# A change to a kernel

A Trainium2 kernel in Tile. Each change is traced through the code before it is run; then its result is given, and at the end why.

## The inputs

From the reference program:

~~~python
D_MODEL = 1024
BATCH = 1
SEQ = 256
DEPTH = 1
D_MIX = 2 * D_MODEL
D_SSD = D_MIX // 2
D_SC = D_MIX - D_SSD
SSD_HEADDIM = 64
SSD_HEADS = D_SSD // SSD_HEADDIM
SSD_GROUPS = 4
SSD_HPG = SSD_HEADS // SSD_GROUPS
SSD_STATE = 128
SSD_CONV = 4
D_XBC = D_SSD + 2 * SSD_GROUPS * SSD_STATE
CHUNK = 128
SC_GROUPS = 16
SC_CONV = 3
N_META = 16
META_PAD = CHUNK - N_META
IN_COLS = D_SSD + D_XBC + SSD_HEADS + 3 * D_SC
N_EXPERT_GROUPS = 4
EXPERTS_PER_GROUP = 4
N_EXPERTS = N_EXPERT_GROUPS * EXPERTS_PER_GROUP
TOP_K = 2
D_EXPERT = 512
EPS = 1e-6
kernel_name = "hymba_ssd_shortconv_hier_moe_block"
_drawn_inputs = setup_inputs
def setup_inputs(seed: int = 0) -> dict:
    key = jax.random.key(seed)
    ks = jax.random.split(key, 24)
    f32 = jnp.float32
    nrm = lambda k, shp, s: (jax.random.normal(k, shp, f32) * s)
    dt0 = jnp.exp(jax.random.uniform(ks[6], (DEPTH, SSD_HEADS), f32, np.log(1e-3), np.log(1e-1)))
    return {
        "x": jax.random.normal(ks[0], (BATCH, SEQ, D_MODEL), f32),
        "meta_tokens": nrm(ks[1], (N_META, D_MODEL), 1.0),
        "norm_mix": 1.0 + nrm(ks[2], (DEPTH, D_MODEL), 0.02),
        "w_in": nrm(ks[3], (DEPTH, D_MODEL, IN_COLS), D_MODEL ** -0.5),
        "ssd_conv_w": nrm(ks[4], (DEPTH, SSD_CONV, D_XBC), SSD_CONV ** -0.5),
        "ssd_conv_b": nrm(ks[5], (DEPTH, D_XBC), 0.02),
        "dt_bias": dt0 + jnp.log(-jnp.expm1(-dt0)),
        "A_log": jnp.log(jax.random.uniform(ks[7], (DEPTH, SSD_HEADS), f32, 1.0, 16.0)),
        "D_skip": 1.0 + nrm(ks[8], (DEPTH, SSD_HEADS), 0.1),
        "ssd_norm": 1.0 + nrm(ks[9], (DEPTH, D_SSD), 0.02),
        "sc_conv_w": nrm(ks[10], (DEPTH, SC_CONV, D_SC), SC_CONV ** -0.5),
        "sc_norm": 1.0 + nrm(ks[11], (DEPTH, D_SC), 0.02),
        "w_out": nrm(ks[12], (DEPTH, D_MIX, D_MODEL), D_MIX ** -0.5),
        "norm_ffn": 1.0 + nrm(ks[13], (DEPTH, D_MODEL), 0.02),
        "router_group_w": nrm(ks[14], (DEPTH, D_MODEL, N_EXPERT_GROUPS), D_MODEL ** -0.5),
        "router_group_b": nrm(ks[15], (DEPTH, N_EXPERT_GROUPS), 0.01),
        "router_expert_w": nrm(ks[16], (DEPTH, D_MODEL, N_EXPERTS), D_MODEL ** -0.5),
        "router_expert_b": nrm(ks[17], (DEPTH, N_EXPERTS), 0.01),
        "expert_w_gate": nrm(ks[18], (DEPTH, N_EXPERTS, D_MODEL, D_EXPERT), D_MODEL ** -0.5),
        "expert_w_up": nrm(ks[19], (DEPTH, N_EXPERTS, D_MODEL, D_EXPERT), D_MODEL ** -0.5),
        "expert_w_down": nrm(ks[20], (DEPTH, N_EXPERTS, D_EXPERT, D_MODEL), D_EXPERT ** -0.5),
        "norm_final": 1.0 + nrm(ks[21], (D_MODEL,), 0.02),
    }
def setup_inputs(seed=0):
    import zlib
    import numpy as np
    out = dict(_drawn_inputs(seed))
    spreads = {}
    factors = {'ssd_conv_b': 2.734,
     'ssd_norm': 2.791,
     'sc_norm': 4.348,
     'norm_ffn': 3.066,
     'router_group_b': 64.0,
     'router_expert_b': 6.744,
     'norm_final': 7.586}
    for name, (base, spread) in spreads.items():
        noise = np.random.default_rng([zlib.crc32(name.encode()), seed]).standard_normal(out[name].shape)
        drawn = base * np.exp(spread * noise) if base else spread * noise
        out[name] = __import__('jax').numpy.asarray(drawn.astype(out[name].dtype))
    for name, factor in factors.items():
        out[name] = (out[name] * factor).astype(out[name].dtype)
    return out
~~~

## The kernel

This version passes the check below. Parts that the changes do not touch are left out, as marked.

~~~python
import concourse.bass as bass
import concourse.tile as tile
from concourse import mybir
from concourse._compat import with_exitstack
from contextlib import ExitStack, nullcontext
F32 = mybir.dt.float32
F32R = mybir.dt.float32r
BF = mybir.dt.bfloat16
I32 = mybir.dt.int32
AF = mybir.ActivationFunctionType
OP = mybir.AluOpType
AX = mybir.AxisListType
PSUM = bass.MemoryType.PSUM
DRAM = bass.MemoryType.DRAM
L, NM, S, D = 272, 16, 256, 1024
KT = 8
# ... lines 17 to 22 stand in the diff
def raw(ap, offset, dims):
    return bass.AP(tensor=ap.tensor, offset=ap.offset + offset, ap=dims)
@with_exitstack
def body(ctx, tc, x, meta_tokens, norm_mix, w_in, ssd_conv_w, ssd_conv_b, dt_bias, A_log, D_skip,
         ssd_norm, sc_conv_w, sc_norm, w_out, norm_ffn, router_group_w, router_group_b,
# ... lines 28 to 30 left out
    V, A, G, T = nc.vector, nc.scalar, nc.gpsimd, nc.tensor
    ctx.enter_context(tc.manual_schedule())
    cp = ctx.enter_context(tc.tile_pool(name="consts", bufs=1))
    ps = ctx.enter_context(tc.tile_pool(name="psum", bufs=2, space=PSUM))
    dr = ctx.enter_context(tc.tile_pool(name="dram", bufs=1, space=DRAM))
    ring = ctx.enter_context(tc.tile_pool(name="ring", bufs=RING))
    def dump(name, ap):
        if dbg is not None and name in dbg:
            nc.sync.dma_start(dbg[name], ap)
    def slot(name, pool=None):
        return (pool or ring).tile([128, 2048], F32, name=name, tag="S")
    def bank(tag, name):
        return ps.tile([128, 512], F32, name=name, tag=tag, bufs=2)
    acc = [[ps.tile([128, 512], F32, name="acc%d%d" % (b, n), bufs=1) for n in range(2)] for b in range(2)]
    CH = [("B", 2048), ("C", 2560), ("xs0", 1024), ("xs1", 1536), ("z0", 0), ("z1", 512),
          ("c0", 4112), ("h0", 5136), ("b0", 3088), ("c1", 4624), ("h1", 5648), ("b1", 3600)]
    NIN = 2 * len(CH)
    NW = NIN + 8
    stream, home = {}, {}
    nload = [0, 0]
    between = []
    def load(n, pool=None):
        for j in range(nload[0], min(nload[0] + n, NW + 96)):
            nload[0] += 1
            if pool is None:
# ... lines 56 to 58 left out
            if j < NIN:
                w = w.rearrange("p (k c) -> p k c", k=KT)
                q = 2 if j == 0 else 1
                for i in range(q):
                    nc.sync.dma_start(w[:, :, i * (256 // q):(i + 1) * (256 // q)],
                                      raw(w_in, CH[j // 2][1] + 256 * (j % 2) + i * (256 // q),
                                          [[6160, 128], [128 * 6160, KT], [1, 256 // q]]))
                    for a in between[:3]:
                        nc.sync.dma_start(*a)
                    del between[:3]
            elif j < NW:
                w = w.rearrange("p (k c) -> p k c", k=2)
                nc.sync.dma_start(w, raw(w_out, (j - NIN) * 256 * D, [[D, 128], [128 * D, 2], [1, D]]))
            else:
                pair, r = divmod(j - NW, 12)
# ... lines 74 to 81 stand in the diff
    idt = cp.tile([128, 128], F32, name="idt")
    eps = cp.tile([128, 1], F32, name="eps")
    sl = cp.tile([128, CAP], F32, name="sl")
    gf = cp.tile([128, KT], F32, name="gf")
    rk = cp.tile([128, 2, NE], F32, name="rk")
    comb = cp.tile([128, 2, NE], F32, name="comb")
    fcol = cp.tile([128, KT], F32, name="fcol")
# ... lines 89 to 92 left out
    up = eu.enter_context(tc.tile_pool(name="upool", bufs=1, side="right"))
    es = ExitStack()
    bp = es.enter_context(tc.tile_pool(name="bconsts", bufs=1))
    wk = es.enter_context(tc.tile_pool(name="bwork", bufs=2))
    def small(name, cols=L):
        return wk.tile([128, L], F32, name=name, tag="s", bufs=3)[:, :cols]
    v = {}
    xt = slot("xt").rearrange("p (b d) -> p b d", b=2)
    sA = slot("sA")
    gmix = sA[:, 0:1024]
    mt, gmt, mu, blocks = (sA[:, 1024 + 128 * i:1152 + 128 * i] for i in range(4))
# ... lines 104 to 110 stand in the diff
    mask = sC[:, 1088:1488]
    upper, nupper, below = (sC[:, 1488 + 128 * i:1616 + 128 * i] for i in range(3))
    zero = sC[:, 1968:1969]
    wer = st[:, 896:1024].rearrange("p (k c) -> p k c", k=KT)
    wgr = sC[:, 1872:1904].rearrange("p (k c) -> p k c", k=KT)
    nc.sync.dma_start(mt, raw(meta_tokens, 0, [[128, 128], [1, 128]]))
    for b in range(2):
        for n in range(2):
            nc.sync.dma_start(xt[:, b, 512 * n:512 * n + 512], raw(x, 128 * D * b + 512 * n, [[D, 128], [1, 512]]))
        if b == 0:
# ... lines 121 to 127 stand in the diff
    norms = bp.tile([128, 8], F32, name="norms")
    row = lambda p, n: raw(p, 0, [[128, n], [1, 128]])
# ... lines 130 to 136 stand in the diff
                (wer, raw(router_expert_w, 0, [[16, 128], [2048, KT], [1, 16]])),
                (rbias[:, 0:4], raw(router_group_b, 0, [[0, 128], [1, 4]])),
                (rbias[:, 4:20], raw(router_expert_b, 0, [[0, 128], [1, 16]]))]
    load(6)
    G.iota(jp, pattern=[[1, 128]], base=0, channel_multiplier=-1, allow_small_or_imprecise_dtypes=True)
    V.memset(eps, EPS)
    V.tensor_scalar(idt, jp, 0.0, None, op0=OP.is_equal)
    warm = bp.tile([128, 1], F32, name="warm")
    A.activation(warm, eps, AF.Sqrt)
    G.iota(half[:2], pattern=[[1, 128]], base=64, channel_multiplier=-64, allow_small_or_imprecise_dtypes=True)
    G.iota(mask[:, 0:256], pattern=[[1, 256]], base=16, channel_multiplier=-1, allow_small_or_imprecise_dtypes=True)
    G.iota(mask[:, 256:400], pattern=[[1, 144]], base=0, channel_multiplier=-1, allow_small_or_imprecise_dtypes=True)
    lowm = bp.tile([128, 4, 4], F32, name="lowm")
    G.iota(lowm, pattern=[[1, 4], [-1, 4]], base=0, channel_multiplier=0, allow_small_or_imprecise_dtypes=True)
    V.memset(zero, 0.0)
    onesb = bp.tile([128, 128], BF, name="onesb")
# ... lines 153 to 155 left out
    f0 = slot("f0").bitcast(F32R)
    G.iota(sl, pattern=[[1, CAP]], base=-1024, channel_multiplier=0, allow_small_or_imprecise_dtypes=True)
    mean = bp.tile([128, 2, 32], F32, name="mean")
    V.memset(mean[:, 0], 1.0 / 256)
    V.memset(mean[:, 1], 0.0)
    V.memset(mean[0:64, 1, 0:16], 1.0 / 64)
    V.memset(mean[64:128, 1, 16:32], 1.0 / 64)
    V.tensor_scalar(upper, jp, 0.0, None, op0=OP.is_ge)
    V.tensor_scalar(nupper, jp, 0.0, -1.0, op0=OP.is_ge, op1=OP.mult)
    V.tensor_scalar(below, jp, 0.0, None, op0=OP.is_lt)
    sup = bp.tile([128, 128], BF, name="sup")
    V.tensor_scalar(sup, jp, 0.0, None, op0=OP.is_gt)
    uh = up.tile([128, KT, L], F32R, name="uh")
    ul = up.tile([128, KT, L], F32R, name="ul")
    un, rr = {}, {}
# ... lines 171 to 177 left out
        rr[b] = r = norms[:, b:b + 1]
# ... lines 179 to 186 left out
        A.activation(mu, mt, AF.Square, accum_out=norms[:, 2:3])
# ... lines 188 to 192 left out
        V.scalar_tensor_tensor(mu, mt, r, gmt, op0=OP.mult, op1=OP.mult)
# ... lines 194 to 201 left out
    def x_part(b, n, c0=0, c1=512):
        T.matmul(acc[b][n][:, c0:c1], idt, xt[:, b, 512 * n + c0:512 * n + c1], start=(c0 == 0), stop=False,
                 skip_group_check=True)
    def u_turn(b, q):
        t0 = NM + 128 * b
        p = bank(("pj", "m")[q], "up").rearrange("p (k t) -> p k t", k=4)
        for i in range(4):
            k = 4 * q + i
            T.transpose(p[:, i], un[b][:, k * 128:(k + 1) * 128], idt)
        A.activation(uh[:, 4 * q:4 * q + 4, t0:t0 + 128], p, AF.Copy)
        return p
    def u_low(b, q, p):
        t0 = NM + 128 * b
        V.tensor_tensor(ul[:, 4 * q:4 * q + 4, t0:t0 + 128], p,
                        uh[:, 4 * q:4 * q + 4, t0:t0 + 128].bitcast(F32), op=OP.subtract)
    units = [("dt", 0, 0, 0)]
    for j, (name, _) in enumerate(CH):
        t0 = {"B": 0, "C": 12, "x": 0, "z": NM, "c": 14, "h": 14, "b": NM}[name[0]]
        units += [(name, 2 * j + c // 2, c, t0) for c in range(4)]
    NU = len(units)
    units += [("o", NIN + k // 2, k, 0) for k in range(16)]
    at = {(u[0], u[2]): i for i, u in enumerate(units)}
    parts = {}
    def split_hi(i):
        if i >= len(units) or i in parts:
            return
        name, j, c, _ = units[i]
# ... lines 229 to 241 stand in the diff
            A.activation(parts[i][3], yt(c), AF.Copy)
    def split_lo(i):
        if i >= len(units):
# ... lines 245 to 252 stand in the diff
            V.tensor_tensor(yl, yt(c), yh.bitcast(F32), op=OP.subtract)
    def project(i):
# ... lines 255 to 265 stand in the diff
        for st_, mv in ((yh, wh), (yl, wh), (yh, wl)):
# ... lines 267 to 281 stand in the diff
        V.scalar_tensor_tensor(ab, at_, -1.0, at_, op0=OP.mult, op1=OP.max)
        A.activation(ee, ab, AF.Exp, scale=-1.0)
    def dt_softplus(n):
        hp = ab
        if n == 0:
            V.tensor_scalar(s2, ee, 2.0, None, op0=OP.add)
# ... lines 288 to 290 left out
            V.tensor_scalar(hp, zz, 1.0 / 17, None, op0=OP.mult)
        else:
            for c in ((15, 13, 11, 9), (7, 5, 3))[n - 1]:
                V.scalar_tensor_tensor(hp, hp, 1.0 / c, zz, op0=OP.add, op1=OP.mult)
    def dt_last():
        hp, dtt, dA = ab, v["dtt"], v["dA"]
        V.scalar_tensor_tensor(hp, hp, 1.0, s2, op0=OP.add, op1=OP.mult)
        V.tensor_scalar(at_, at_, 0.0, None, op0=OP.max)
        V.scalar_tensor_tensor(dtt.rearrange("p b h -> p (b h)"), hp, 2.0, at_, op0=OP.mult, op1=OP.add)
        V.scalar_tensor_tensor(dA, dtt, -1.0, ea[:, None, :].to_broadcast([128, 3, 16]), op0=OP.mult, op1=OP.mult)
    def dt_sums():
        dtt, dA = v["dtt"], v["dA"]
        kp = bank("m", "kp")
# ... lines 304 to 312 left out
        aT = wk.tile([128, 512], F32, name="r", tag="r")[:16, :S]
# ... lines 314 to 316 left out
        adr = dr.tile([16, S], F32, name="adr")
        nc.sync.dma_start(adr, aT)
        for a in range(2):
            v["abc", a] = slot("abc%d" % a).rearrange("p (h q) -> p h q", h=8)
            nc.sync.dma_start(v["abc", a], raw(adr, 8 * S * a, [[0, 128], [S, 8], [1, S]]))
        dump("dtt", dtt)
        dump("aT", aT)
    dcol = bp.tile([128, 8], F32, name="dcol")
    col = bp.tile([128, 128], F32, name="col")
# ... lines 326 to 331 stand in the diff
    gssd = col[:, 104:112]
    gsc = col[:, 112:120]
    gfr = col[:, 120:128]
    def columns():
        prp = bank("m", "prp")
        T.transpose(prp[:, :128], pr, idt)
        V.tensor_copy(col, prp[:, :128])
        A.activation(ea, alog, AF.Exp)
        V.tensor_scalar(mask, mask, 0.0, None, op0=OP.is_ge)
# ... lines 341 to 343 left out
        V.tensor_mul(half[:2], half[:2], half2[:2])
    def columns4():
        dkp = bank("m", "dkp")
        T.matmul(dkp[:, :8], half[:2], dsk, start=True, stop=True)
# ... lines 348 to 357 stand in the diff
        V.memset(wr[:, :, 20:32], 0.0)
        V.tensor_scalar(lowm, lowm, 0.0, 2e-38, op0=OP.is_le, op1=OP.mult)
    def xs_(t):
        return v["xs", t // 4][:, t % 4]
# ... lines 362 to 364 left out
    def cb_part(g):
        Ct, cbm = v["Ct"], v["cbm"]
        p = bank("m", "cbp")
# ... lines 368 to 372 left out
    def xdt_part(t):
        dtt = v["dtt"]
        p = bank("m", "xT").rearrange("p (b f) -> p b f", b=4)
        for b in range(2):
            T.transpose(p[:, b], xs_(t)[:, 128 * b:128 * (b + 1)], idt)
        T.transpose(p[:16, 2], xs_(t)[:, 256:272], idt)
        f = slice(128 * t, 128 * (t + 1))
        V.tensor_tensor(v["xdt"][:, 0:2, f].rearrange("p b (h d) -> p b h d", h=2),
                        p[:, 0:2].rearrange("p b (h d) -> p b h d", h=2),
                        dtt[:, 0:2, 2 * t:2 * t + 2][:, :, :, None].to_broadcast([128, 2, 2, 64]), op=OP.mult)
# ... lines 383 to 390 left out
        V.tensor_scalar(seg2, seg2, 0.0, None, op0=OP.min)
        A.activation(seg2, seg2, AF.Exp)
    def decay(g):
        seg = v["seg", g % 2]
# ... lines 395 to 402 left out
    def decay_cb(g):
        seg, seg2, cbm = v["seg", g % 2], v["seg2"], v["cbm"]
# ... lines 405 to 407 left out
    def y_part(g):
        seg, seg2, xdt, xdt2 = v["seg", g % 2], v["seg2"], v["xdt"], v["xdt2"]
        yp = bank("m", "yp").rearrange("p (t q) -> p t q", t=2)
        for tt in range(2):
            t = 2 * g + tt
            for w in range(3):
                for hf in range(2):
                    i = 2 * tt + hf
                    o = yp[64 * hf:64 * hf + 64, tt]
                    f = slice(128 * t + 64 * hf, 128 * t + 64 * hf + 64)
                    tpos = (0, 64 * hf)
                    if w == 0:
                        T.matmul(o, xdt[:, 0, f], seg[:, i, 0:256], start=True, stop=False, tile_position=tpos)
                    elif w == 1:
                        T.matmul(o[:, 112:256], xdt[:, 1, f], seg[:, i, 256:400], start=False, stop=False,
                                 tile_position=tpos)
                    else:
                        T.matmul(o[:, 240:256], xdt2[:, f], seg2[:, 4 * g + i], start=False, stop=True,
                                 tile_position=tpos)
        for tt in range(2):
            t = 2 * g + tt
            V.scalar_tensor_tensor(yt(t), xs_(t)[:, NM:], dcol[:, t:t + 1], yp[:, tt], op0=OP.mult, op1=OP.add)
    def z_silu():
        zs = v["zs"]
        for hf in range(2):
            A.activation(zs[:, 4 * hf:4 * hf + 4], zs[:, 4 * hf:4 * hf + 4], AF.Silu)
    def y_gate(hf):
# ... lines 435 to 458 stand in the diff
            V.scalar_tensor_tensor(y, y, gcol[:, c:c + 1], q, op0=OP.mult, op1=OP.mult)
# ... lines 460 to 466 stand in the diff
            n, o = L - f, f - t0
            s = small("cv", n)
            A.activation(s, p[:, o:o + n], AF.Identity, bias=cb[:, ft:ft + 1], scale=cw[:, 3, ft:ft + 1])
            for sh in (1, 2, 3):
                lo = max(0, sh - o)
                V.scalar_tensor_tensor(s[:, lo:], p[:, o - sh + lo:o - sh + n], cw[:, 3 - sh, ft:ft + 1],
                                       s[:, lo:], op0=OP.mult, op1=OP.add)
            rr["cv", i] = s
        elif name[0] == "z":
            A.activation(v["zs"][:, 4 * int(name[1]) + c], p, AF.Copy)
        elif name[0] == "c":
            A.activation(cc[:, c], p, AF.Copy)
# ... lines 479 to 484 left out
    def second(i):
        name, j, c, t0 = units[i]
        if name[0] in "BCx":
            dst = Bt[:, c] if name == "B" else v["Ct"][:, c] if name == "C" else xs_(4 * int(name[-1]) + c)
            A.activation(dst, rr.pop(("cv", i)), AF.Silu)
        elif name[0] == "h":
            t = 4 * int(name[1]) + c
            y = yt(8 + t)
            A.activation(y, cc[:, c, 2:258], AF.Copy, scale=scw[:, 2, t:t + 1])
# ... lines 494 to 498 left out
    def before(name, c, f, *a):
        pre.setdefault(at[name, c] if isinstance(name, str) else name, []).append((f, a))
    B, C, X0, Z = at["B", 0], at["C", 0], at["xs0", 0], at["z0", 0]
    before(B, 0, columns)
    before(B + 1, 0, dt_turn)
    for n in range(3):
        before(C + 1 + n, 0, dt_softplus, n)
    before(C + 4, 0, dt_last)
    before(C + 5, 0, dt_sums)
    before(X0, 0, columns2)
    before(X0 + 1, 0, columns3)
    before(X0 + 2, 0, columns4)
    before(X0 + 3, 0, columns5)
    for g in range(4):
        before(C + 3 + g, 0, cb_part, g)
    for t in range(8):
        before(X0 + 3 + t, 0, xdt_part, t)
    before(Z + 1, 0, decay2)
    for g in range(4):
        s_ = Z + 1 + 3 * g
        before(s_, 0, decay, g)
        before(s_ + 1, 0, decay_exp, g)
        before(s_ + 2, 0, decay_cb, g)
        before(s_ + 3, 0, y_part, g)
    before(Z + 13, 0, z_silu)
    before(Z + 14, 0, y_gate, 0)
# ... lines 525 to 536 stand in the diff
    END = len(units)
# ... lines 538 to 545 stand in the diff
        for first_, _, *a in HELD:
            if first_ == i and a:
                w = slot("h%d" % len(v))
                v[a[0]] = w if len(a) == 1 else w[:, 0:a[1] * a[2]].rearrange("p (a b) -> p a b", a=a[1])
        if i == C:
# ... lines 551 to 557 left out
    def fill(i):
        used = lambda k: min((k + 1) // 2, NW)
        left = lambda k: RING - sum(h[0] <= k <= h[1] for h in HELD) + used(k)
        load(max(0, min(left(k) for k in range(i + 1, END + 1)) - nload[1]))
    V.tensor_reduce(ends, idt.rearrange("p (t k) -> p t k", k=KT), axis=AX.X, op=OP.add)
    V.tensor_copy(blocks.rearrange("p (t k) -> p t k", k=KT), ends[:, :, None].to_broadcast([128, NM, KT]))
# ... lines 564 to 569 stand in the diff
    u_squares(0)
    u_root(0)
    m_scale()
    x_part(0, 1, 0, 256)
    mp = m_turn()
# ... lines 575 to 594 left out
    for i, (name, j, c, t0) in enumerate(units):
# ... lines 596 to 629 left out
    hT, turned_ = {}, {}
# ... lines 631 to 636 left out
    last = [NU + 14, NU + 15]
    def h_copy(b, n, c0=0, c1=512):
# ... lines 639 to 667 left out
    def scores(b):
        V.scalar_tensor_tensor(lg[:, b], (rp, hq)[b][:, 0:20], rs[:, b:b + 1], rbias, op0=OP.mult, op1=OP.add)
    def places(b, step):
        if step == 0:
            l5 = lg[:, b].rearrange("p (s i) -> p s i", i=4)
            gt[b] = small("gt", 80).rearrange("p (s i j) -> p s i j", i=4, j=4)
            V.tensor_tensor(gt[b], l5[:, :, None, :].to_broadcast([128, 5, 4, 4]),
                            l5[:, :, :, None].to_broadcast([128, 5, 4, 4]), op=OP.subtract)
        elif step == 1:
            V.tensor_tensor(gt[b], gt[b], lowm[:, None].to_broadcast([128, 5, 4, 4]), op=OP.is_ge)
        elif step == 2:
            V.tensor_reduce(cnt[:, b], gt[b], axis=AX.X, op=OP.add)
        else:
            V.scalar_tensor_tensor(mem[:, b].rearrange("p (g i) -> p g i", g=4), cnt[:, b, 1:5], 1.5,
                                   cnt[:, b, 0][:, :, None].to_broadcast([128, 4, 4]), op0=OP.is_lt, op1=OP.is_gt)
    def ranks(b):
# ... lines 684 to 687 left out
        V.scalar_tensor_tensor(rk[:, b], mem[:, b], -1024.0, p, op0=OP.mult, op1=OP.add)
    def pick(P, pair, b):
        V.tensor_tensor(P[:, b], sl[:, None].to_broadcast([128, 2, CAP]),
                        rk[:, b, 2 * pair:2 * pair + 2][:, :, None].to_broadcast([128, 2, CAP]), op=OP.is_equal)
    def gather(b, q, p, i0=0, i1=4):
        for i in range(i0, i1):
# ... lines 694 to 702 stand in the diff
        h_copy(0, n)
    for n in range(2):
        h_squares(0, n)
    h_first(0)
    for i in last:
# ... lines 708 to 716 left out
    out_product(last[0], 1, (1,))
    load(1)
    out_product(last[1], 1, (1,))
# ... lines 720 to 740 left out
    V.reciprocal(rs[:, 1:2], rs[:, 1:2])
    places(0, 3)
    h_scale(0)
    h_scale(1)
# ... lines 745 to 762 stand in the diff
        T.matmul(rp[0:1, 96:112], onesb[:, 0:1], mem[:, b], start=(b == 0), stop=(b == 1))
    most = cp.tile([1, 1], F32, name="most")
    mosti = cp.tile([1, 1], I32, name="mosti")
    V.tensor_reduce(most, rp[0:1, 96:112], axis=AX.X, op=OP.max)
    V.tensor_copy(mosti, most)
    for q in range(2):
        gather(1, q, xp[q])
    es.close()
    wk = ctx.enter_context(tc.tile_pool(name="dwork", bufs=1, reuse_waits="tile"))
    free = []
    dump("hh", hh)
    def refill(n):
        for i in range(n):
            if nload[0] < NW + 96:
                load(1, free.pop(0))
    def weights(tm):
# ... lines 779 to 782 left out
        V.tensor_reduce(mx, l10, axis=AX.X, op=OP.max)
        V.tensor_tensor(ex, l10, mx[:, :, None].to_broadcast([128, 10, 4]), op=OP.subtract)
        A.activation(ex, ex, AF.Exp)
        V.tensor_scalar(top, cnt, 1.5, None, op0=OP.is_lt)
        V.memset(top[:, :, 0], 1.0)
        V.tensor_tensor(ex, ex, top.rearrange("p b s i -> p (b s) i"), op=OP.mult)
# ... lines 789 to 803 left out
    def back(P, cm):
# ... lines 805 to 807 left out
        for s in range(2):
            for b in range(2):
                T.matmul(p[64 * s:64 * s + 64, 256:259], P[:, b, s], cm[:, b, s], start=(b == 0), stop=(b == 1),
                         tile_position=(0, 64 * s))
        PT = wk.tile([128, S], F32R, name="PT", tag="PT")
        ws = wk.tile([128, 1], F32, name="ws", tag="ws")
        A.activation(PT, p[:, 0:256], AF.Copy)
        V.tensor_reduce(ws, p[:, 256:259], axis=AX.X, op=OP.add)
        return PT, ws
    def half_product(o, X, w, k, c, first_, last_):
        for s in range(2):
            T.matmul(o[64 * s:64 * s + 64], X[:, 128 * k + 64 * s:128 * k + 64 * s + 64], w[:, s, c],
                     start=first_, stop=last_, tile_position=(0, 64 * s))
    def turned(hb, hd=None):
        hbk = hb.rearrange("p (m k) -> p k m", k=4)
        p = bank("m", "hbp")
        for k in range(4):
            T.transpose(p[:, 128 * k:128 * (k + 1)], hbk[:, k], idt)
        if hd is None:
            hd = wk.tile([128, 512], F32, name="hd", tag="Yl")
        V.tensor_copy(hd, p)
        return hd
    def weighed(y, ws, Y=None):
        Yh, Yl = Y or [wk.tile([128, 512], F32R, name=n, tag=n) for n in ("Yh", "Yl")]
        A.activation(Yh, y, AF.Copy, scale=ws)
        V.scalar_tensor_tensor(Yl, y, ws, Yh.bitcast(F32), op0=OP.mult, op1=OP.subtract)
        return Yh, Yl
    def scatter(b, n, PT, Y, stop=False):
# ... lines 836 to 843 stand in the diff
                      p.rearrange("p (k m) -> p k m", k=4))
    def w_of(pair, kind, q):
        return stream[NW + 12 * pair + 4 * kind + q]
    def rows(X, p, q):
        V.tensor_tensor(X[:, 4 * q:4 * q + 4], p, gf[:, 4 * q:4 * q + 4][:, :, None].to_broadcast([128, 4, 128]),
                        op=OP.mult)
    h3 = wk.tile([128, 2, D], BF, name="h3")
    tm = wk.tile([128, S], F32, name="tm", tag="PT")
    X = wk.tile([128, KT, 128], F32, name="X")
    for q in range(2):
        rows(X, xp[q], q)
    weights(tm)
    ws0 = wk.tile([128, 1], F32, name="ws", tag="ws")
    P = wk.tile([128, 2, 2, CAP], BF, name="P", bufs=2)
# ... lines 858 to 861 left out
    rem = [wk.tile([128, 512], F32R, name="rem", tag=t).bitcast(BF) for t in ("Yh", "Yl")]
    for b in range(2):
        A.activation(hparts[0][b], hh[:, b], AF.Copy)
        if b == 0:
            A.activation(ws0, eps, AF.Silu)
        V.tensor_tensor(hh[:, b], hh[:, b], hparts[0][b], op=OP.subtract)
        A.activation(hparts[1][b], hh[:, b], AF.Copy)
        V.tensor_tensor(rem[b], hh[:, b], hparts[1][b], op=OP.subtract)
# ... lines 870 to 886 left out
    def over():
        with tc.For_i(0, NE // 2, 1) as iv:
# ... lines 889 to 904 left out
            for r in range(1, S // CAP):
# ... lines 906 to 908 left out
                Xo = wk.tile([128, KT, 128], F32, name="X")
# ... lines 910 to 922 left out
                for n in range(2):
# ... lines 924 to 927 left out
                    for b in range(2):
                        scatter(b, n, PTo, Yo)
    rv = nc.values_load(mosti, min_val=0, max_val=S)
    left = {}
    s3 = wk.tile([128, 2], F32, name="s3")
    s4 = wk.tile([128, 2, 2], F32, name="s4")
    for pair in range(8):
        last = pair == 7
        Xf = X.rearrange("p k t -> p (k t)")
        for kind in range(2):
            g = bank("pj", "gu")
            for k in range(KT):
                half_product(g, Xf, w_of(pair, kind, k // 2), k, slice(k % 2 * 512, k % 2 * 512 + 512), k == 0,
                             k == KT - 1)
                if k % 2:
                    used(1)
                for f in left.pop((kind, k), []):
                    f()
            if kind == 0:
                hb = wk.tile([128, 512], F32, name="hb", tag="Yh")
                A.activation(hb, g, AF.Silu)
                if last:
                    ff = slot("fin", free.pop(0))
                    dg, fin = ff[:, 0:1024].rearrange("p (k m) -> p k m", k=KT), ff[:, 1024:2048]
                    oo = slot("o", free.pop(0)).rearrange("p (b d) -> p b d", b=2)
                    on1 = oo[:, 0, 0:128]
# ... lines 954 to 959 stand in the diff
                        pick(Pn, pair + 1, b)
            else:
                V.tensor_mul(hb, hb, g)
        if last:
# ... lines 964 to 986 stand in the diff
        Y = weighed(ys[0], ws)
        def rest(PT=PT, ws=ws, y=ys[1], Y=Y):
            for b in range(2):
                scatter(b, 0, PT, Y)
            return weighed(y, ws)
        keep = []
        left[0, 1] = [lambda f=rest, k=keep: k.append(f())]
# ... lines 994 to 1018 stand in the diff
    root(0)
    V.reciprocal(s3[:, 0:1], s3[:, 0:1])
    for n in range(2):
        squares_of(1, n)
    norm_part(0, 0, 256)
    first_sum(1)
    root(1)
# ... lines 1026 to 1033 stand in the diff
def kernel(**inputs):
    import numpy as _np
    import concourse.bacc as _bacc
    from concourse.bass_utils import run_bass_kernel_spmd as _run
    nc = _bacc.Bacc("TRN2", target_bir_lowering=False, num_devices=1)
    arrays, args = {}, {}
    for name in _INS:
        a = _np.ascontiguousarray(inputs[name])
        arrays["in_" + name] = a
        args[name] = nc.dram_tensor("in_" + name, a.shape, mybir.dt.from_np(a.dtype), kind="ExternalInput").ap()
    o = nc.dram_tensor("out_0", (1, S, D), F32, kind="ExternalOutput").ap()
# ... lines 1045 to 1048 left out
~~~

## The check

Each version is built for the chip and then run in the instruction-level simulator with its race detector on. The run must end, and the outputs must be finite and agree with the reference within bounds. A version can fail by a data race, a semaphore race, a deadlock, NaN or inf, wrong values, a read of memory that it has not written, or a refusal by the build. The simulator fills memory that was never written with NaN and refuses most reads of bytes that still belong to an earlier tile. Tile gives a tile its slot at its first write; tiles of one tag take their slots in the order in which the code first writes them, while other ready work may be reordered; a deadlock over slots is found when the kernel is built.

## Change 1, to the kernel above

~~~diff
--- before.py
+++ after.py
@@ -17,6 +17,8 @@
 NE, CAP = 16, 64
 EPS = 1e-6
 RING, RING2 = 21, 3
+HALVES = [(0, 512), (512, 512)]
+ENDS = [(0, 512), (512, 256), (768, 256)]
 DUM = 5
 def on_pool(name, c):
     return name not in ("o", "dt") and c % 2 == (name != "c1")
@@ -74,8 +76,7 @@
                 kind, q = divmod(r, 4)
                 src = (expert_w_gate, expert_w_up, expert_w_down)[kind]
                 w = w.rearrange("p (s c) -> p s c", s=2)
-                for c in range(0, 1024, 512 if j == NW + 95 else 1024):
-                    n = 512 if j == NW + 95 else 1024
+                for c, n in ENDS if j == NW + 95 else HALVES if j == NW + 94 else [(0, 1024)]:
                     nc.sync.dma_start(w[:, :, c:c + n], raw(src, 2 * pair * D * 512 + 1024 * q + c,
                                                             [[4096, 128], [D * 512, 2], [1, n]]))
             stream[j] = w
@@ -104,7 +105,6 @@
     ends = sA[:, 1536:1552]
     st = slot("sB")
     pr, jp, half, half2 = (st[:, 128 * i:128 * i + 128] for i in range(4))
-    selr = st[:, 512:768].rearrange("p (a c) -> p a c", a=2)
     wdt = st[:, 768:896].rearrange("p (k c) -> p k c", k=KT)
     sC = slot("sC")
     Bt = sC[:, 0:1088].rearrange("p (g t) -> p g t", g=4)
@@ -121,7 +121,8 @@
             nc.sync.dma_start(gmt, raw(norm_mix, 0, [[0, 16], [128, 8], [1, 128]]))
             nc.sync.dma_start(gmix, raw(norm_mix, 0, [[0, 128], [1, D]]))
     nc.sync.dma_start(wdt, raw(w_in, 3072, [[6160, 128], [128 * 6160, KT], [1, 16]]))
-    dtb = bp.tile([16, 1], F32, name="dtb")
+    dtb = bp.tile([32, 1], F32, name="dtb")
+    V.memset(dtb, 0.0)
     dsk = bp.tile([2, 8], F32, name="dsk")
     rbias = bp.tile([128, 20], F32, name="rbias")
     alog, ea, ones, nones = (sC[:, 1904 + 16 * i:1920 + 16 * i] for i in range(4))
@@ -130,7 +131,7 @@
     between += [(pr[a:a + n, :], row(p, n)) for p, a, n in (
         (ssd_conv_b, 0, 16), (ssd_conv_w, 16, 64), (sc_conv_w, 80, 24), (ssd_norm, 104, 8), (sc_norm, 112, 8),
         (norm_ffn, 120, 8))]
-    between += [(dtb, raw(dt_bias, 0, [[1, 16], [1, 1]])), (alog, raw(A_log, 0, [[0, 128], [1, 16]])),
+    between += [(dtb[:16], raw(dt_bias, 0, [[1, 16], [1, 1]])), (alog, raw(A_log, 0, [[0, 128], [1, 16]])),
                 (dsk, raw(D_skip, 0, [[1, 2], [2, 8]])), (gf, raw(norm_ffn, 0, [[KT, 128], [1, KT]])),
                 (fcol, raw(norm_final, 0, [[KT, 128], [1, KT]])),
                 (wgr, raw(router_group_w, 0, [[4, 128], [512, KT], [1, 4]])),
@@ -229,13 +230,14 @@
         if name == "o":
             src = stream[j][:, c % 2]
         else:
-            src = wdt if name == "dt" else stream[j][:, :, c % 2 * 128:c % 2 * 128 + 128]
+            src = wdt if i == 0 else stream[j][:, :, c % 2 * 128:c % 2 * 128 + 128]
         f = slot("f%d" % i).bitcast(F32R) if i else f0
         h, l = f[:, 0:1024], f[:, 1024:2048]
         if name != "o":
             h, l = (t.rearrange("p (k c) -> p k c", k=KT) for t in (h, l))
-        m = slice(0, 128 if i or name == "o" else 16)
-        A.activation(h if name == "o" else h[:, :, m], src, AF.Copy)
+        if i == 0:
+            h, l = h[:, :, 0:16], h[:, :, 16:32]
+        A.activation(h, src, AF.Copy)
         parts[i] = [src, h, l]
         if name == "o":
             parts[i] += [v["yp"][:, 2 * (c % 4) + a].bitcast(F32R) for a in range(2)]
@@ -245,8 +247,6 @@
             return
         name, j, c, _ = units[i]
         src, h, l = parts[i][:3]
-        if i == 0:
-            h, l = h[:, :, 0:16], l[:, :, 0:16]
         (G if on_pool(name, c) else V).tensor_tensor(l, src, h.bitcast(F32), op=OP.subtract)
         if name == "o":
             yh, yl = parts[i][3:]
@@ -255,11 +255,12 @@
         name, j, c, t0 = units[i]
         _, wh, wl = parts.pop(i)
         p = bank("pj", "p_%s_%d" % (name, c))[:, :L - t0]
-        n = 0
-        for st_, mv in ((wh, uh), (wl, uh), (wh, ul)):
+        w0 = f0[:, 0:1024].rearrange("p (k c) -> p k c", k=KT)
+        terms = ((wh, uh), (wl, uh), (wh, ul)) if i else ((w0, uh), (w0, ul))
+        for st_, mv in terms:
             for k in range(KT):
-                T.matmul(p, st_[:, k, :], mv[:, k, t0:], start=(n == 0), stop=(n == 3 * KT - 1))
-                n += 1
+                T.matmul(p, st_[:, k, :], mv[:, k, t0:], start=(k == 0 and st_ is terms[0][0] and mv is uh),
+                         stop=(k == KT - 1 and mv is ul))
         return p
     def out_product(i, b, ns=(0, 1)):
         wh, wl, yh, yl = parts[i][1:]
@@ -267,15 +268,16 @@
             for n in ns:
                 T.matmul(acc[b][n], st_[:, 128 * b:128 * (b + 1)], mv[:, 512 * n:512 * (n + 1)],
                          start=False, stop=False, skip_group_check=True)
-    araw = sA[:16, 0:L]
+    araw = sA[:32, 0:L]
+    stack = sA[:32, 1552:1568]
     tm = sA[:, 288:528]
     at_, ab, ee, s2, zz = (tm[:, 48 * i:48 * i + 48] for i in range(5))
     kk = bp.tile([128, 64], F32, name="kk")
     def dt_turn():
         tp = bank("m", "tp")
         for b in range(2):
-            T.transpose(tp[:, 16 * b:16 * b + 16], araw[:, 128 * b:128 * (b + 1)], idt[:16, :16])
-        T.transpose(tp[:16, 32:48], araw[:, 256:272], idt[:16, :16])
+            T.matmul(tp[:, 16 * b:16 * b + 16], araw[:, 128 * b:128 * (b + 1)], stack, start=True, stop=True)
+        T.matmul(tp[:16, 32:48], araw[:, 256:272], stack, start=True, stop=True)
         V.memset(at_[:, 32:48], 0.0)
         V.tensor_copy(at_[:, 0:32], tp[:, 0:32])
         V.tensor_copy(at_[:16, 32:48], tp[:16, 32:48])
@@ -326,6 +328,7 @@
     sel = bp.tile([128, 2, 128], F32R, name="sel")
     wr = bp.tile([128, KT, 32], F32, name="wr")
     four = bp.tile([128, 32], F32, name="four")
+    odd = bp.tile([128, 2], F32, name="odd")
     cb = col[:, 0:16]
     cw = col[:, 16:80].rearrange("p (k t) -> p k t", k=4)
     scw = col[:, 80:104].rearrange("p (k t) -> p k t", k=3)
@@ -348,10 +351,12 @@
         V.tensor_copy(dcol, dkp[:, :8])
     def columns5():
         V.tensor_reduce(four, idt.rearrange("p (a c) -> p c a", a=4), axis=AX.X, op=OP.add)
-        V.tensor_copy(selr[:, 0], four[:, 0:1].to_broadcast([128, 128]))
-        V.tensor_copy(selr[:, 1, 0:64], four[:, 0:1].to_broadcast([128, 64]))
-        V.tensor_copy(selr[:, 1, 64:128], four[:, 16:17].to_broadcast([128, 64]))
-        V.tensor_copy(sel, selr)
+        two = st[:, 512:514]
+        V.tensor_reduce(two, four.rearrange("p (a b c) -> p a b c", a=2, b=8)[:, :, 0], axis=AX.X, op=OP.add)
+        V.tensor_copy(sel[:, 0], two[:, 0:1].to_broadcast([128, 128]))
+        V.tensor_copy(sel[:, 1].rearrange("p (a c) -> p a c", a=2), two[:, :, None].to_broadcast([128, 2, 64]))
+        V.tensor_reduce(odd, idt.rearrange("p (a c) -> p c a", c=2), axis=AX.X, op=OP.add)
+        V.tensor_tensor(odd[:, 0:1], odd[:, 0:1], odd[:, 1:2], op=OP.subtract)
     def columns3():
         V.tensor_tensor(wr[:, :, 0:4], wgr, gfr[:, :, None].to_broadcast([128, KT, 4]), op=OP.mult)
         V.tensor_tensor(wr[:, :, 4:20], wer, gfr[:, :, None].to_broadcast([128, KT, 16]), op=OP.mult)
@@ -435,24 +440,25 @@
         V.tensor_tensor(yt(4 * hf, 4), yt(4 * hf, 4), v["zs"][:, 4 * hf:4 * hf + 4], op=OP.mult)
     def squares(t, n):
         A.activation(v["ysq", t // 8][:, t % 8:t % 8 + n], v["y", t // 8][:, t % 8:t % 8 + n], AF.Square)
+    def pairs(hf):
+        q = v["ysq", 0][:, 4 * hf:4 * hf + 4].rearrange("p (a b) t -> p a b t", b=2)
+        G.tensor_tensor(q[:, :, 0], q[:, :, 0], q[:, :, 1], op=OP.add)
     def sums(key, t, n, kind):
         q = bank("m", "nq")[:, :S]
         for i in range(4):
-            for a in range(n):
-                T.matmul(q[32 * i:32 * i + 32], mean[:, kind], v["ysq", t // 8][:, t % 8 + n * i + a], start=(a == 0), stop=(a == n - 1),
-                         tile_position=(0, 32 * i))
+            T.matmul(q[32 * i:32 * i + 32], mean[:, kind], v["ysq", t // 8][:, t % 8 + n * i], start=True, stop=True,
+                     tile_position=(0, 32 * i))
         r = small("nr", S)
         A.activation(r, q, AF.Sqrt, bias=eps)
         V.reciprocal(r, r)
-        rh, rl = (wk.tile([128, 512], F32, name="r", tag="r")[:, :S].bitcast(F32R) for a in range(2))
+        rh, rr[key] = (wk.tile([128, 512], F32, name="r", tag="r")[:, :S].bitcast(F32R) for a in range(2))
         V.tensor_copy(rh, r)
-        V.tensor_tensor(rl, r, rh.bitcast(F32), op=OP.subtract)
-        rr[key] = (rh, rl)
+        V.tensor_scalar(r, r, odd[:, 1:2], None, op0=OP.mult)
+        V.scalar_tensor_tensor(rr[key], rh.bitcast(F32), odd[:, 0:1], r, op0=OP.mult, op1=OP.add)
     def scaled(key, t, n, kind, i, gcol):
         q = bank("m", "nb")[:, :S]
         rows = slice(32 * i, 32 * i + 32)
-        for a in range(2):
-            T.matmul(q, sel[rows, kind], rr[key][a][rows], start=(a == 0), stop=(a == 1), tile_position=(32 * i, 0))
+        T.matmul(q, sel[rows, kind], rr[key][rows], start=True, stop=True, tile_position=(32 * i, 0))
         for a in range(n):
             c = n * i + a
             y = yt(t + c)
@@ -460,7 +466,7 @@
     def first(i, p):
         name, j, c, t0 = units[i]
         if name == "dt":
-            V.tensor_scalar(araw, p[:16], dtb, None, op0=OP.add)
+            V.tensor_scalar(araw, p[:32], dtb, None, op0=OP.add)
         elif name[0] in "BCx":
             ft = {"B": 8 + c, "C": 12 + c}.get(name, 4 * int(name[-1]) + c if name[0] == "x" else 0)
             f = NM if name == "C" else 0
@@ -525,12 +531,14 @@
     before(Z + 15, 0, y_gate, 1)
     before(Z + 16, 0, squares, 0, 4)
     before(Z + 17, 0, squares, 4, 4)
-    before(Z + 18, 0, sums, "ssd", 0, 2, 0)
+    before(Z + 17, 0, pairs, 0)
+    before(Z + 18, 0, pairs, 1)
+    before(Z + 19, 0, sums, "ssd", 0, 2, 0)
     for i in range(4):
-        before(Z + 20 + i, 0, scaled, "ssd", 0, 2, 0, i, gssd)
-    before("c1", 2, sums, 0, 8, 1, 1)
+        before(Z + 21 + i, 0, scaled, "ssd", 0, 2, 0, i, gssd)
+    before(Z + 25, 0, sums, 0, 8, 1, 1)
     for i in range(4):
-        before(at["h1", i], 0, scaled, 0, 8, 1, 1, i, gsc)
+        before(Z + 27 + i, 0, scaled, 0, 8, 1, 1, i, gsc)
     before("o", 2, sums, 1, 12, 1, 1)
     for i in range(4):
         before("o", 4 + i, scaled, 1, 12, 1, 1, i, gsc[:, 4:8])
@@ -538,8 +546,8 @@
     HELD = [(0, 0), (0, C + 4), (0, X0 + 3), (0, C + 6), (C, Z + 13, "CX"), (C + 3, Z + 13, "CB"), (C + 3, Z + 4),
             (C + 3, Z + 10), (X0, Z + 7, ("xs", 0), 4, L), (X0 + 4, Z + 13, ("xs", 1), 4, L),
             (X0 + 3, Z + 13, "xdt", 2, D), (Z, Z + 15, "zs", 8, S), (Z + 4, at["o", 7], ("y", 0), 8, S),
-            (at["h0", 0], at["o", 15], ("y", 1), 8, S), (NU - 2, END, "yp", 8, S), (Z + 1, Z + 13, ("seg", 0), 4, 400),
-            (Z + 1, Z + 13, ("seg", 1), 4, 400), (Z + 16, Z + 18, ("ysq", 0), 8, S),
+            (at["h0", 0], at["o", 13], ("y", 1), 8, S), (NU - 2, END, "yp", 8, S), (Z + 1, Z + 13, ("seg", 0), 4, 400),
+            (Z + 1, Z + 13, ("seg", 1), 4, 400), (Z + 16, Z + 19, ("ysq", 0), 8, S),
             (at["b0", 0], at["o", 2], ("ysq", 1), 8, S), (at["c0", 0], at["b0", 0], "cc0", 4, 258),
             (at["c1", 0], at["b1", 0], "cc1", 4, 258), (END, END)] + 3 * [(0, END)] + [(0, at["h1", 0]), (0, 0)]
     def hold(i):
@@ -564,6 +572,7 @@
     for i in range(DUM):
         T.matmul(acc[0][0][:, 0:128], idt, idt, start=True, stop=True)
     V.tensor_copy(f0, zero.to_broadcast([128, 2048]))
+    V.tensor_add(stack, idt[:32, 0:16], idt[:32, 16:32])
     t = {}
     m_sums()
     x_part(0, 0)
@@ -694,9 +703,9 @@
             T.matmul(p[:, i], hh[:, b].rearrange("p (m k) -> p k m", k=KT)[:, 4 * q + i],
                      P[:, b].rearrange("p s c -> p (s c)"), start=(b == 0 and i == 0), stop=(b == 1),
                      skip_group_check=True)
-    def busy(n, p):
+    def busy(n):
         for i in range(n):
-            T.matmul(p[:, 384:512], idt, idt, start=True, stop=True)
+            T.matmul(turned_[1, 1, 0][:, 0:128], idt, idt, start=True, stop=True)
     for i in last:
         out_product(i, 0)
     for n in range(2):
@@ -745,18 +754,21 @@
     for q in range(2):
         logits(1, q)
     logits_part(1)
+    busy(1)
     ranks(0)
+    busy(1)
     P = bp.tile([128, 2, 2, CAP], F32, name="P")
     pick(P, 0, 0)
     logits_sum(1)
+    busy(0)
     scores(1)
     xp = [bank(tag, "xp").rearrange("p (k t) -> p k t", k=4) for tag in ("pj", "m")]
     gather(0, 0, xp[0])
     for i in range(4):
         places(1, i)
-    gather(0, 1, xp[1], 0, 2)
+    gather(0, 1, xp[1], 0, 1)
     ranks(1)
-    gather(0, 1, xp[1], 2, 4)
+    gather(0, 1, xp[1], 1, 4)
     pick(P, 0, 1)
     A.activation(selg[:, 0, 0:1], eps, AF.Exp)
     for b in range(2):
@@ -836,8 +848,8 @@
         for part in Y:
             T.matmul(acc[b][n], PT[:, 128 * b:128 * (b + 1)], part, start=False,
                      stop=stop and part is Y[-1], skip_group_check=True)
-    def fin_part(q):
-        p = bank("pj", "fp")
+    def fin_part(q, tag):
+        p = bank(tag, "fp")
         for i in range(4):
             T.matmul(p[:, 128 * i:128 * i + 128], on1, dg[:, 4 * q + i], start=True, stop=True)
         V.tensor_copy(fin.rearrange("p (m k) -> p k m", k=KT)[:, 4 * q:4 * q + 4],
@@ -954,6 +966,8 @@
                     V.memset(on1, 1.0)
                     V.tensor_tensor(dg, idt[:, None].to_broadcast([128, KT, 128]),
                                     fcol[:, :, None].to_broadcast([128, KT, 128]), op=OP.mult)
+                    left[1, 1] = [lambda: fin_part(0, "pj")]
+                    left[1, 3] = [lambda: fin_part(1, "m")]
                 if not last:
                     Pn = wk.tile([128, 2, 2, CAP], BF, name="P", bufs=2)
                     for b in range(2):
@@ -964,23 +978,19 @@
             with tc.If(rv > CAP):
                 over()
             A.activation(s3[:, 0:1], eps, AF.Sqrt)
+            hd = turned(hb)
         PT, ws = back(P, cparts[:, :, 2 * pair:2 * pair + 2])
         if not last:
             X = wk.tile([128, KT, 128], F32, name="X")
             gather3(Pn, X, 0)
-        else:
-            fin_part(0)
-        hd = turned(hb)
-        if not last:
+            hd = turned(hb)
             gather3(Pn, X, 1)
             P = Pn
-        else:
-            fin_part(1)
-        ys = [bank("m", "yd") for n in range(2)]
+        ys = [bank(tag, "yd") for tag in (("m", "m", "pj") if last else ("m", "m"))]
         for k in range(4):
             w = w_of(pair, 2, k)
-            for n in range(2):
-                half_product(ys[n], hd, w, k, slice(512 * n, 512 * n + 512), k == 0, k == 3)
+            for y, (c, n) in zip(ys, ENDS if last else HALVES):
+                half_product(y[:, 0:n], hd, w, k, slice(c, c + n), k == 0, k == 3)
             used(1)
         if last:
             break
@@ -994,25 +1004,30 @@
         left[0, 3] = [lambda b=b, PT=PT, k=keep: scatter(b, 1, PT, k[0]) for b in range(2)]
     w = wk.tile([128, KT, 128], F32R, name="X").rearrange("p k t -> p (k t)")
     Y1 = ff[:, 0:512]
-    Y = weighed(ys[0], ws, [wk.tile([128, 512], F32R, name="Yh", tag="Yh"), w[:, 512:1024]])
-    A.activation(Y1[:, 0:256], ys[1][:, 0:256], AF.Copy, scale=ws)
-    V.tensor_scalar(Y1[:, 256:512], ys[1][:, 256:512], ws, None, op0=OP.mult)
+    Yh, Yl = wk.tile([128, 512], F32R, name="Yh", tag="Yh"), w[:, 512:1024]
+    A.activation(Yh, ys[0], AF.Copy, scale=ws)
+    for n in range(2):
+        A.activation(Y1[:, 256 * n:256 * n + 256], ys[1 + n][:, 0:256], AF.Copy, scale=ws)
+    V.scalar_tensor_tensor(Yl, ys[0], ws, Yh.bitcast(F32), op0=OP.mult, op1=OP.subtract)
     for b in range(2):
-        scatter(b, 0, PT, Y[:1])
+        scatter(b, 0, PT, [Yh])
     for b in range(2):
-        scatter(b, 0, PT, Y[1:], True)
-        scatter(b, 1, PT.bitcast(F32), [Y1], True)
+        for c in range(2):
+            T.matmul(acc[b][1][:, 256 * c:256 * c + 256], PT.bitcast(F32)[:, 128 * b:128 * (b + 1)],
+                     Y1[:, 256 * c:256 * c + 256], start=False, stop=True, skip_group_check=True)
+            if c == 0:
+                scatter(b, 0, PT, [Yl], True)
     def norm_part(b, c0, w):
         c = slice(c0, c0 + w)
         V.scalar_tensor_tensor(oo[:, b, c], acc[b][c0 // 512][:, c0 % 512:c0 % 512 + w], s3[:, b:b + 1], fin[:, c],
                                op0=OP.mult, op1=OP.mult)
-        (nc.sync, A)[c0 // 512].dma_start(raw(out, b * 128 * D + c0, [[D, 128], [1, w]]), oo[:, b, c])
+        (A if c0 == 512 else nc.sync).dma_start(raw(out, b * 128 * D + c0, [[D, 128], [1, w]]), oo[:, b, c])
     def squares_of(b, n):
         A.activation(oo[:, b, 512 * n:512 * n + 512], acc[b][n], AF.Square, accum_out=s4[:, b, n:n + 1])
+    def first_sum(b):
+        V.tensor_scalar(s4[:, b, 0:1], s4[:, b, 0:1], 1.0 / D, EPS, op0=OP.mult, op1=OP.add)
     def root(b):
         A.activation(s3[:, b:b + 1], s4[:, b, 1:2], AF.Sqrt, bias=s4[:, b, 0:1], scale=1.0 / D)
-    def first_sum(b):
-        V.tensor_scalar(s4[:, b, 0:1], s4[:, b, 0:1], 1.0 / D, EPS, op0=OP.mult, op1=OP.add)
     squares_of(0, 0)
     first_sum(0)
     squares_of(0, 1)
@@ -1026,8 +1041,9 @@
     norm_part(0, 256, 256)
     norm_part(0, 512, 512)
     V.reciprocal(s3[:, 1:2], s3[:, 1:2])
-    for n in range(2):
-        norm_part(1, 512 * n, 512)
+    norm_part(1, 0, 512)
+    norm_part(1, 512, 256)
+    norm_part(1, 768, 256)
 _INS = ["x", "meta_tokens", "norm_mix", "w_in", "ssd_conv_w", "ssd_conv_b", "dt_bias", "A_log", "D_skip",
         "ssd_norm", "sc_conv_w", "sc_norm", "w_out", "norm_ffn", "router_group_w", "router_group_b",
         "router_expert_w", "router_expert_b", "expert_w_gate", "expert_w_up", "expert_w_down", "norm_final"]
~~~

### Trace

1. Hunks in order.
- HALVES and ENDS constants; loads NW+94 and NW+95 are split by them.
- `selr` removed. `dtb` becomes [32,1] with a memset, and the DMA goes into `dtb[:16]`.
- `split_hi`, `split_lo`, `project`: for unit 0, hi and lo are packed into columns 0:16 and 16:32 of `f0`, with two terms.
- `araw` spans 32 partitions; new `stack` = `sA[:32, 1552:1568]`; `dt_turn` uses matmuls.
- `odd`, `two` and `sel` are rebuilt in `columns5`.
- Schedule shifts; HELD ends changed for ("y",1) and ("ysq",0).
- `busy` writes `turned_[1, 1, 0]`; the gather split moves.
- `fin_part` moves into `left`; `turned(hb)` moves; three `ys` banks on the last pair.
- Final weighing, scatter and output DMAs are split.

2. Loads. ENDS covers 0:512, 512:768 and 768:1024; HALVES covers 0:1024. `w_of(7, 2, k)` is NW+84+8+k, so k=2 and k=3 are the two split loads. All columns are written.

3. The dt unit. `f0` is zeroed in full before the splits. `h` is `[:, :, 0:16]` of the first-half view and `l` is `[:, :, 16:32]` of the second-half view, because `h, l = h[:, :, 0:16], h[:, :, 16:32]` needs a careful reading: both slices come from `h`.

4. Correction to step 3: both lie in `f0[:, 0:1024]`, which is `w0`. Output rows 0..15 are wh·(uh+ul), rows 16..31 are wl·(uh+ul), and the rest are zero. `start` holds only for k=0 with `mv is uh`; in the dt case the second term has `mv is ul`, so it stays false. For other units the second term has `st_` = wl, also false. `stop` falls on the last matmul. Units with name "dt" and i == 0 coincide.

5. `araw = p[:32] + dtb`: rows 16..31 get bias 0 from the memset, which precedes the DMA into `dtb[:16]` in program order, and Tile tracks that overlap. `stack[p, c]` = 1 for p = c or p = c+16, so araw.T @ stack adds the hi and lo rows with the bias once. Do the bytes collide? `blocks` ends at 1536, `ends` is 1536:1552, `stack` is 1552:1568, `tm` is 288:528. `araw` takes columns 0:272 of `gmix`, now on 32 rows; the reads of `gmix` are left out, and they feed `uh`, which `p` depends on. Both inputs of `tensor_add` start at partition 0. Each `start=True` matmul into `tp` writes its own columns once; a first-matmul flag clears bits and leaves data (the Trainium skill, "PSUM — Partial Sum Buffer"). sA is held to C+4 = 9 and `dt_turn` runs at B+1 = 2.

6. `columns5`. `four[p, c]` = 1 where p mod 32 = c. The view c = 16a+2b+c' at c' = 0 reduced over b gives `two[p, a]` = 1 for even p with (p mod 32)//16 = a. `odd[:,0]` becomes +1 on even and −1 on odd partitions; `odd[:,1]` is 1 on odd ones. `two` lies in `st[:, 512:514]`, the old `selr` bytes, written before read, at X0+3, the end of sB's hold.

7. `sums`. `r` is scaled to 0 on even partitions and kept on odd ones. `rr[key]` = rh·odd0 + r gives rh on even rows and r − rh on odd rows. Hi sits on even rows and lo on odd rows, so the selector must pick one even and one odd row.

8. `scaled`. `sel[:, 0]` is `two[:, 0]` broadcast: 1 on rows 0, 2, …, 14 of each quadrant. That is eight even rows and no odd row. Would q then be 8·rh? Recheck the rearrange: `"p (a b c) -> p a b c", a=2, b=8` on 32 columns gives c = 2, shape [128,2,8,2]. The index `[:, :, 0]` has three entries: p, a, then b = 0. The result is [128,2,2], with c left and reduced. So `two[p, a]` = four[p,16a] + four[p,16a+1].

9. That corrects step 6: `two[:,0]` is 1 on rows 0 and 1 mod 32, `two[:,1]` on rows 16 and 17. Kind 0 sums rows 0 and 1, which hold the same mean since `mean[:, 0]` is constant: rh + (r − rh) = r. Kind 1 uses rows 0,1 for columns 0:64 and rows 16,17 for 64:128, matching `mean[0:64, 1, 0:16]` and `mean[64:128, 1, 16:32]`. The precision equals the old two-term form.

10. `pairs`. Tiles 0,2 (hf 0) and 4,6 (hf 1) receive the sum of each pair; `sums` with n=2 reads tiles 0,2,4,6. `squares(0,4)` runs at Z+16, `squares(4,4)` and `pairs(0)` at Z+17, `pairs(1)` at Z+18, `sums` at Z+19, and the hold is extended to Z+19. All operands are SBUF, legal for GpSimd; q[:,:,0] in place is an exact overlap.

11. Schedule. Z = 17, c0 = 25, h0 = 29, b0 = 33, c1 = 37, h1 = 41, b1 = 45, NU = 49. "ssd" sums at 36, scaled at 38..41; key 0 sums at 42, scaled at 44..47; key 1 sums at 51. Tag "r" has two slots: each `sums` takes both, and `rr["ssd"]` is last read at 41, before 42; key 0 ends at 47, before 51. `rh` is read only inside `sums`. The squares into ("ysq",1) for tiles 12..15 come with b1 in omitted lines; `sums` at 42 reads tiles 8..11 before b1 begins at 45.

12. Ring count. Releasing ("y",1) at o13 = 62 in the count affects k = 63..65, where `used(k)` = min((k+1)//2, 32) is already 32. Its slot can arrive once those reads finish, and the expert loads are not consumed before then. The order inside the unit loop is left out.

13. `busy`. Does it overwrite live data? `busy(1)` follows `logits_part(1)`, after `logits(1, q)`. What `turned_[1, 1, 0]` is and who reads it is left out. The second `busy` follows `ranks(0)`, which may take an "m" bank; whether the old tile then stays live across three allocations cannot be read here. `busy(0)` issues nothing.

14. Last pair, banks. `left[1,1]` and `left[1,3]` are set at kind 0 and popped at kind 1. "pj": g0 (released after Silu), g1, fp0: two live. Then `ys[2]` needs one; both are done. "m": fp1, `hbp`, back's bank, then `ys[0]`, `ys[1]`, which wait for `hd`, PT and ws copies, all earlier in order. `fin` is complete before the `If`. `hd` has tag "Yl", and `turned(hb)` comes after the `If`. `hb` (tag "Yh") stays live across `over` as before the change; its allocations there are left out.

15. Tail. `Y1` = `ff[:, 0:512]` overwrites `dg`, whose reads ended in `fin_part`. `ys[1]` holds columns 512:768, `ys[2]` 768:1024, landing in `acc[b][1]` halves with `start=False`. `acc[b][0]` gets Yh and Yl once each. `Yh` follows `hb`, consumed by `turned`. The output covers 0:256, 256:512, 512:1024 and 0:512, 512:768, 768:1024.

16. Weighing. No printed line shows a fault; the arithmetic of the dt packing and the even/odd selector holds. The riskiest visible access is the new `sel` against `rr[key]`, closed by the `[:, :, 0]` index on b. The open points are `busy` and the ring count, both resting on omitted lines. The forecast is a pass.

Verdict before the run: it passes the check (chance of passing: 72 in 100).

### Result

The version passed the check.

## Why change 1 passed

A near version failed with a data race:

~~~text
PsumBankConflict: PSUM bank conflict (core 0): PE WRITE(nb_1752) and the earlier PE WRITE(nb_1752) both use PSUM bank 7, partitions 0-31, and nothing orders them: the earlier instruction is PE instruction #1015 and engine PE is only synchronized with PE instructions through #966. PSUM collision: two Tensor Engine matmuls from different row tiles (stationary operands at SBUF partitions 0 and 32, tiling mode 32x128) write the same PSUM bank quadrant (partitions 0-127 and 0-127) without ordering. The PE array runs different row tiles of one tiling mode concurrently; on trn2 this is NRT error 1004 (PSUM_COLLISION) at 4 or more fp32 columns per matmul and silently wrong sums at 1-2 columns.
[cut]
~~~

From that version to this one (the hunks that bear on the fault; 6 others are left out):

~~~diff
--- before.py
+++ after.py
@@ -352,8 +352,10 @@
     def columns5():
         V.tensor_reduce(four, idt.rearrange("p (a c) -> p c a", a=4), axis=AX.X, op=OP.add)
-        V.tensor_copy(selr[:, 0], four[:, 0:1].to_broadcast([128, 128]))
-        V.tensor_copy(selr[:, 1, 0:64], four[:, 0:1].to_broadcast([128, 64]))
-        V.tensor_copy(selr[:, 1, 64:128], four[:, 16:17].to_broadcast([128, 64]))
-        V.tensor_copy(sel, selr)
+        two = st[:, 512:514]
+        V.tensor_reduce(two, four.rearrange("p (a b c) -> p a b c", a=2, b=8)[:, :, 0], axis=AX.X, op=OP.add)
+        V.tensor_copy(sel[:, 0], two[:, 0:1].to_broadcast([128, 128]))
+        V.tensor_copy(sel[:, 1].rearrange("p (a c) -> p a c", a=2), two[:, :, None].to_broadcast([128, 2, 64]))
+        V.tensor_reduce(odd, idt.rearrange("p (a c) -> p c a", c=2), axis=AX.X, op=OP.add)
+        V.tensor_tensor(odd[:, 0:1], odd[:, 0:1], odd[:, 1:2], op=OP.subtract)
     def columns3():
         V.tensor_tensor(wr[:, :, 0:4], wgr, gfr[:, :, None].to_broadcast([128, KT, 4]), op=OP.mult)
@@ -439,29 +441,27 @@
     def squares(t, n):
         A.activation(v["ysq", t // 8][:, t % 8:t % 8 + n], v["y", t // 8][:, t % 8:t % 8 + n], AF.Square)
+    def pairs(hf):
+        q = v["ysq", 0][:, 4 * hf:4 * hf + 4].rearrange("p (a b) t -> p a b t", b=2)
+        G.tensor_tensor(q[:, :, 0], q[:, :, 0], q[:, :, 1], op=OP.add)
     def sums(key, t, n, kind):
         q = bank("m", "nq")[:, :S]
         for i in range(4):
-            for a in range(n):
-                T.matmul(q[32 * i:32 * i + 32], mean[:, kind], v["ysq", t // 8][:, t % 8 + n * i + a], start=(a == 0), stop=(a == n - 1),
-                         tile_position=(0, 32 * i))
+            T.matmul(q[32 * i:32 * i + 32], mean[:, kind], v["ysq", t // 8][:, t % 8 + n * i], start=True, stop=True,
+                     tile_position=(0, 32 * i))
         r = small("nr", S)
         A.activation(r, q, AF.Sqrt, bias=eps)
         V.reciprocal(r, r)
-        rh, rl = (wk.tile([128, 512], F32, name="r", tag="r")[:, :S].bitcast(F32R) for a in range(2))
+        rh, rr[key] = (wk.tile([128, 512], F32, name="r", tag="r")[:, :S].bitcast(F32R) for a in range(2))
         V.tensor_copy(rh, r)
-        V.tensor_tensor(rl, r, rh.bitcast(F32), op=OP.subtract)
-        rr[key] = (rh, rl)
-    def spread(key, kind):
-        qs = [bank("m", "nb").rearrange("p (a t) -> p a t", a=2) for a in range(2)]
-        for a in range(2):
-            for i in range(4):
-                T.matmul(qs[i // 2][:, i % 2], sel[32 * i:32 * i + 32, kind], rr[key][a][32 * i:32 * i + 32],
-                         start=(a == 0 and i % 2 == 0), stop=(a == 1), tile_position=(32 * i, 0), skip_group_check=True)
-        rr[key] = qs
-    def scaled(key, t, n, i, gcol):
+        V.tensor_scalar(r, r, odd[:, 1:2], None, op0=OP.mult)
+        V.scalar_tensor_tensor(rr[key], rh.bitcast(F32), odd[:, 0:1], r, op0=OP.mult, op1=OP.add)
+    def scaled(key, t, n, kind, i, gcol):
+        q = bank("m", "nb")[:, :S]
+        rows = slice(32 * i, 32 * i + 32)
+        T.matmul(q, sel[rows, kind], rr[key][rows], start=True, stop=True, tile_position=(32 * i, 0))
         for a in range(n):
             c = n * i + a
             y = yt(t + c)
-            V.scalar_tensor_tensor(y, y, gcol[:, c:c + 1], rr[key][i // 2][:, i % 2], op0=OP.mult, op1=OP.mult)
+            V.scalar_tensor_tensor(y, y, gcol[:, c:c + 1], q, op0=OP.mult, op1=OP.mult)
     def first(i, p):
         name, j, c, t0 = units[i]
~~~

The place most open to a break was the broadcast in `scaled`, where four row tiles, at `tile_position=(32 * i, 0)`, each write all 128 partitions of a PSUM bank. The line that keeps it right is `q = bank("m", "nb")[:, :S]` inside `scaled`: each call takes a new tile and issues one matmul into it, so no PSUM tile is written by two row tiles. The same line protected the kernel before the change, whose two matmuls per call shared one row tile.

The near version's `spread` took two tiles for four row tiles. `qs[i // 2][:, i % 2]` sends i = 0 and i = 1 into `qs[0]`, back to back, at disjoint columns. The message names such a pair: two PE writes of `nb_1752`, bank 7, "stationary operands at SBUF partitions 0 and 32", unordered. The rule is in the message and in the Trainium skill, "PSUM — Partial Sum Buffer": different row tiles may not use one bank at the same time, software must order them, and error 1004 was measured at four or more fp32 columns. These matmuls write 256 columns, so harm on a chip is likely (not run).

The single matmul stays correct because `two` selects rows 0 and 1, or 16 and 17, which hold `rh` and `r - rh`.

The trace in hindsight. The trace closed the arithmetic but never tested the row-tile bank rule: step 8 read `scaled` without noting that `bank("m", "nb")` is fresh per call. Steps 8 and 9 decided the values.

Step 6 was false: "`two[p, a]` = 1 for even p with (p mod 32)//16 = a"; it is 1 on rows 0, 1 and 16, 17. Step 8's "eight even rows and no odd row" followed from it; `sel[:, 0]` has one of each, as step 9 corrected. Step 3's "second-half view" was false; `l` lies in `f0[:, 0:1024]`, as step 4 corrected.

Step 12's range "k = 63..65" was one too wide: the old hold of ("y",1) ended at o15 = 64, so the change alters the count at k = 63 and 64 only. Steps 5 and 11 to 14 rested on left-out lines. The pass settles `busy`, the ring count and `over` for the simulator run only.

To carry over. When a change regroups matmuls that carry different row values in `tile_position`, check which PSUM tile each one writes: two row tiles of one tiling mode writing the same PSUM bank quadrant with nothing ordering them collide even at disjoint columns, and a separate tile per row tile avoids it.
